# A change to a kernel

A Trainium2 kernel in raw Bass. Each change is traced through the code before it is run; then its result is given, and at the end why.

## The inputs

From the reference program:

~~~python
D_MODEL = 1024
BATCH = 1
SEQ = 512
DEPTH = 2
HEAD_DIM = 64
N_HEADS_DIL = 6
N_HEADS_DSA = 4
N_HEADS_MLA = 6
MIX_WIDTH = (N_HEADS_DIL + N_HEADS_DSA + N_HEADS_MLA) * HEAD_DIM
DILATIONS = ((128, 1), (512, 4), (2048, 16))
IDX_HEADS = 8
IDX_DIM = 64
DSA_TOPK = 256
Q_BLOCK = 128
MLA_Q_RANK = 256
MLA_KV_RANK = 128
MLA_NOPE = 64
MLA_ROPE = 32
MLA_V = 64
ROPE_THETA = 10000.0
N_BUCKETS = 32
MAX_DISTANCE = 2048
N_BIAS_HEADS = N_HEADS_DIL + N_HEADS_DSA
N_EXPERTS = 64
TOP_K = 8
EXPERT_FF = 256
SHARED_FF = 256
ROUTED_SCALE = 2.5
MOE_BLOCK = 128
DN_ALPHA = (2 * DEPTH) ** 0.25
DN_BETA = (8 * DEPTH) ** -0.25
LN_EPS = 1e-5
RMS_EPS = 1e-6
IN_SIZES = (
    N_HEADS_DIL * HEAD_DIM, N_HEADS_DIL * HEAD_DIM, N_HEADS_DIL * HEAD_DIM,
    N_HEADS_DSA * HEAD_DIM, N_HEADS_DSA * HEAD_DIM, N_HEADS_DSA * HEAD_DIM,
    IDX_HEADS * IDX_DIM, IDX_DIM, IDX_HEADS,
    MLA_Q_RANK, MLA_KV_RANK, MLA_ROPE,
)
VALUE_SEGMENTS = (2, 5)
IN_WIDTH = sum(IN_SIZES)
~~~

The reference program's inputs, by name, type and shape:

~~~text
x: float32 [1, 512, 1024]
positions: int32 [1, 512]
w_in: float32 [2, 1024, 2920]
mla_q_norm: float32 [2, 256]
mla_w_uq: float32 [2, 256, 576]
mla_kv_norm: float32 [2, 128]
mla_w_ukv: float32 [2, 128, 768]
w_out: float32 [2, 1024, 1024]
ln1_g: float32 [2, 1024]
ln1_b: float32 [2, 1024]
router_w: float32 [2, 1024, 64]
router_bias: float32 [2, 64]
exp_w1: float32 [2, 64, 1024, 256]
exp_w3: float32 [2, 64, 1024, 256]
exp_w2: float32 [2, 64, 256, 1024]
sh_w1: float32 [2, 1024, 256]
sh_w3: float32 [2, 1024, 256]
sh_w2: float32 [2, 256, 1024]
ln2_g: float32 [2, 1024]
ln2_b: float32 [2, 1024]
rel_bias: float32 [32, 10]
~~~

## The kernel

This version passes the check below. Parts that the changes do not touch are left out, as marked.

~~~python
import math
from contextlib import ExitStack
import numpy as np
import concourse.bass as bass
import concourse.mybir as mybir
from concourse.alu_op_type import AluOpType as ALU
F32 = mybir.dt.float32
I32 = mybir.dt.int32
F32R = mybir.dt.float32r
BF16 = mybir.dt.bfloat16
ACT = mybir.ActivationFunctionType
AX = mybir.AxisListType
P = 128
D, SEQ, DEPTH = 1024, 512, 2
NT = SEQ // P
KD = D // P
HD = 64
H_DIL, H_DSA, H_MLA = 6, 4, 6
DILATIONS = ((128, 1), (512, 4), (2048, 16))
H_IDX = 8
# ... lines 21 to 28 left out
SCALE = HD ** -0.5
# ... lines 30 to 32 left out
CAP = P
# ... lines 34 to 47 left out
CHUNKS = ((C_IW, REST_WIDTH // 2), (C_IW + REST_WIDTH // 2, REST_WIDTH // 2), (C_IK, HD), (C_IQ, 256), (C_IQ + 256, 256),
          (0, 256), (256, 256), (512, 256), (C_DV, 192), (C_DV + 192, 192),
          (C_SQ, 256), (C_SK, 256), (C_SV, 256))
CHUNK_MAX = 256
# ... lines 52 to 54 left out
PEN_AT = {1: 0, 2: 2 * P, 3: 5 * P}
# ... lines 56 to 89 left out
def _places():
    j, held = np.arange(CAP), np.zeros(CAP)
# ... lines 92 to 94 left out
    held[b6 * 64 + b5 * 32 + b4 * 16 + b3 * 8 + b2 * 4 + b1 * 2 + b0] = j
    return held
def _named(ctx, nc, names):
    return {n: ctx.enter_context(nc.semaphore(n)) for n in names.split()}
def _two_views(nc, ctx, name, shape):
    at = -(-nc.sbuf_base // 32) * 32
    loaded = ctx.enter_context(nc.sbuf_tensor(name, shape, F32))
    return loaded, nc.alloc_sbuf_tensor_at(name + "_lo", shape, F32R, offset=at)
# ... lines 103 to 108 left out
def _load_first_chunk(sp, d, sb, l, landed):
    w = d["w_in"][bass.ds(l, 1)].rearrange("o (p k) c -> p (o k) c", k=KD)
    c0, n = CHUNKS[0]
    sp.dma_start(sb["w_chunk"][:], w[:, :, c0:c0 + n]).then_inc(landed, 16)
def _setup(nc, d, sb):
    with ExitStack() as ctx:
        S = _named(ctx, nc, "consts_in x_in table_in positions_in bias_psum bias_row bias_row_out flip0_in flip1_in flip2_in flip3_in flip4_in mask_in bias_turned bias_out bias_stored "
# ... lines 116 to 128 left out
        ps = ctx.enter_context(nc.psum_tensor("ps_bias", [P, 2, 512], F32))
# ... lines 130 to 132 left out
        with nc.Block() as block:
# ... lines 134 to 164 left out
            def _(pe):
                pe.wait_ge(S["table_in"], 48)
                for c in range(2):
                    pe.matmul(ps[0:10, c, 0:half], raw[:], onehot[:, c * half:(c + 1) * half],
# ... lines 169 to 178 left out
            def _(dve):
                dve.wait_ge(S["table_in"], 48)
                for c in range(2):
                    dve.wait_ge(S["bias_psum"], c + 1)
                    dve.scalar_tensor_tensor(out=brow[:, c * half:(c + 1) * half], in0=ps[0:10, c, 0:half],
# ... lines 184 to 198 left out
                    i.then_inc(S["angle"], 1)
                    steps += 1
                    dve.wait_ge(S["angle"], steps)
                dve.wait_ge(S["angle"], steps)
                done(dve.tensor_scalar(turns[:], sines, 1.0 / (2 * math.pi), None, ALU.mult))
                done(dve.tensor_copy(turns_i[:], turns[:]))
                done(dve.tensor_copy(turns[:], turns_i[:]))
                c1 = 6.28125
                c2 = float(np.float32(round((2 * math.pi - c1) * 2 ** 21) / 2 ** 21))
                c3 = 2 * math.pi - c1 - c2
                for part in (c1, c2, c3):
                    done(dve.scalar_tensor_tensor(out=sines, in0=turns[:], scalar=-part, in1=sines,
                                                  op0=ALU.mult, op1=ALU.add))
                done(dve.tensor_scalar(ang[:, :, 0, :], sines, math.pi / 2, None, ALU.add))
                done(dve.tensor_scalar(turns[:], ang[:, :, 0, :], math.pi, -2 * math.pi, ALU.is_gt, ALU.mult))
                done(dve.tensor_tensor(ang[:, :, 0, :], ang[:, :, 0, :], turns[:], ALU.add))
                lim = 3.1415925
                dve.tensor_scalar(ang[:], ang[:], lim, -lim, ALU.min, ALU.max).then_inc(S["quarter"], 1)
            @block.scalar
            def _(act):
                act.wait_ge(S["quarter"], 1)
                act.activation(sb["rope"][:], ang[:], ACT.Sin).then_inc(S["sines"], 1)
                for h in range(10):
                    act.wait_ge(S["bias_turned"], h + 1)
                    act.copy(bias[:, h, :], ps_f[h % 4][:]).then_inc(S["bias_out"], 1)
        _restart(nc, S)
def _units():
    u = [("xT", k) for k in range(KD)]
# ... lines 227 to 236 stand in the diff
    return u
BANKS1 = 8
LOWER_AT = {(3, 8): 7, (2, 0): 8, (2, 10): 9, (1, 6): 10}
def _projections(nc, d, sb, l):
    units = _units()
    place = {x: i for i, x in enumerate(units)}
    chunk_of = {"rest": lambda x: x[1], "ik": lambda x: IK_CHUNK, "iq": lambda x: 3 + x[1] // 2,
                "dqk": lambda x: 5 + x[1] // 2, "dv": lambda x: 8 + x[1], "sqk": lambda x: 10 + x[1] // 2,
                "sv": lambda x: 12}
    last_use = {chunk_of[x[0]](x): u for u, x in enumerate(units) if x[0] in chunk_of}
# ... lines 247 to 253 stand in the diff
        w_lo = ctx.enter_context(nc.sbuf_tensor("w_lo", [P, 2, KD, CHUNK_MAX], F32R))
        xT_hi = ctx.enter_context(nc.sbuf_tensor("xT_hi", [P, KD, SEQ], F32R))
        xT_lo = ctx.enter_context(nc.sbuf_tensor("xT_lo", [P, KD, SEQ], F32R))
        w_uq = ctx.enter_context(nc.sbuf_tensor("w_uq", [P, 2, H_MLA * MQ], F32))
# ... lines 258 to 269 stand in the diff
        score = ctx.enter_context(nc.sbuf_tensor("score", [P, PEN_COLUMNS], F32))
        top8 = ctx.enter_context(nc.sbuf_tensor("top8", [P, 8], F32))
        ms = ctx.enter_context(nc.sbuf_tensor("ms", [P, 2, NT], F32))
        ps = [ctx.enter_context(nc.psum_tensor(f"pp{i}", [P, 512], F32)) for i in range(BANKS1)]
        x_sb = sb["x"]
        junk = score
        ident = sb["ident"][:]
        iw = lambda i, g: rest[:, i, g:g + 1]
        cq = rest[:, :, C_CQ - REST0:C_CKV - REST0]
        ckv = rest[:, :, C_CKV - REST0:C_KR - REST0]
        kraw = rest[:, :, C_KR - REST0:IN_WIDTH - REST0]
        cos, sin = sb["rope"][:, :, 0, :], sb["rope"][:, :, 1, :]
        with nc.Block() as block:
            @block.sync
            def _(sp):
                w = d["w_in"][bass.ds(l, 1)].rearrange("o (p k) c -> p (o k) c", k=KD)
                def chunk(c):
                    if c >= 2:
                        sp.wait_ge(S["w_lo"], c)
                    c0, n = CHUNKS[c]
                    sp.dma_start(wbuf[:, :, 0:n], w[:, :, c0:c0 + n]).then_inc(S["w_in"], 16)
                chunk(1)
                sp.dma_start(g_q[:], d["mla_q_norm"][bass.ds(l, 1)].rearrange("o (j p) -> p (o j)", p=P), allow_slow_non_contiguous=True).then_inc(S["small_in"], 16)
                sp.dma_start(g_kv[:], d["mla_kv_norm"][bass.ds(l, 1)].rearrange("o (j p) -> p (o j)", p=P), allow_slow_non_contiguous=True).then_inc(S["small_in"], 16)
                sp.dma_start(w_uq[:], d["mla_w_uq"][bass.ds(l, 1)].rearrange("o (j p) c -> p (o j) c", p=P)).then_inc(S["small_in"], 16)
                sp.dma_start(w_ukv[:].rearrange("p h a c -> p (h a c)"),
                             d["mla_w_ukv"][bass.ds(l, 1)].rearrange("o p c -> p (o c)")).then_inc(S["small_in"], 16)
                for c in range(2, len(CHUNKS)):
                    if c == len(CHUNKS) - 1:
                        sp.wait_ge(sb["out_stored"], (l + 1) * (16 * NT))
                    chunk(c)
            @block.tensor
            def _(pe):
                waited = set()
                for u, x in enumerate(units):
                    kind = x[0]
# ... lines 306 to 311 stand in the diff
                        pe.wait_ge(S["w_lo"], c + 1)
                        wc_hi, wc_lo = w_hi[:, c % 2], w_lo[:, c % 2]
                    if kind == "xT":
                        for t in range(NT):
                            mm = pe.transpose(out[:, t * P:(t + 1) * P], x_sb[:, t, x[1]::KD], ident)
                    elif kind in ("rest", "dv", "sv"):
                        t = x[-1]
                        n = CHUNKS[c][1]
                        rows = slice(t * P, (t + 1) * P)
                        for k in range(KD):
                            if x == ("rest", 0, 0):
                                pe.wait_ge(S["unit_out"], k + 1)
                                pe.wait_ge(S["xT_lo"], k + 1)
                            pe.matmul(out[:, 0:n], xT_hi[:, k, rows], wc_hi[:, k, 0:n], start=(k == 0), stop=False)
                            pe.matmul(out[:, 0:n], xT_hi[:, k, rows], wc_lo[:, k, 0:n], start=False, stop=False)
                            mm = pe.matmul(out[:, 0:n], xT_lo[:, k, rows], wc_hi[:, k, 0:n],
                                           start=False, stop=(k == KD - 1))
                    elif kind in ("ik", "iq", "dqk", "sqk"):
                        m = x[1] % 2 if kind != "ik" else 0
                        cols = slice(m * P, (m + 1) * P)
                        for k in range(KD):
                            pe.matmul(out[:, :], wc_hi[:, k, cols], xT_hi[:, k, :], start=(k == 0), stop=False)
                            pe.matmul(out[:, :], wc_hi[:, k, cols], xT_lo[:, k, :], start=False, stop=False)
                            mm = pe.matmul(out[:, :], wc_lo[:, k, cols], xT_hi[:, k, :],
                                           start=False, stop=(k == KD - 1))
                    elif kind in ("cqT", "ckvT"):
                        if x == ("cqT", 0):
                            pe.wait_ge(S["latent_ready"], 2 * NT)
                        for t in range(NT):
                            src = cq[:, t, x[1] * P:(x[1] + 1) * P] if kind == "cqT" else ckv[:, t, :]
# ... lines 342 to 352 stand in the diff
                            pe.wait_ge(S["unit_out"], place[("ckvT",)] + 1)
                            pe.wait_ge(S["small_in"], 64)
                        n = H_MLA * MQ // 2
                        for j in range(2):
                            mm = pe.matmul(out[:, 0:n], cqT[:, j, t * P:(t + 1) * P],
                                           w_uq[:, j, c2 * n:(c2 + 1) * n], start=(j == 0), stop=(j == 1))
                    elif kind == "kn":
                        mm = pe.matmul(out[0:HD, :], w_ukv[:, x[1], 0, :], ckvT[:, :], start=True, stop=True)
                    elif kind == "mv":
                        mm = pe.matmul(out[:, 0:H_MLA * HD].rearrange("p (h c) -> p h c", c=HD),
                                       ckvT[:, x[1] * P:(x[1] + 1) * P], w_ukv[:, :, 1, :],
                                       start=True, stop=True)
                    elif kind == "qT":
                        if x[1] == 0:
                            pe.wait_ge(S["q_roped"], 2)
                        for t in range(NT):
                            mm = pe.transpose(out[0:MQ, t * P:(t + 1) * P], q_tm[:, t, x[1], :], ident)
                    elif kind == "krT":
                        pe.wait_ge(S["k_roped"], 2)
                        pe.wait_ge(S["kr_zero"], 1)
                        for t in range(NT):
                            mm = pe.transpose(out[0:MQ, t * P:(t + 1) * P], kr[:, t, :], ident)
                    mm.then_inc(S["unit_made"], 1)
            def halves(c):
                n = CHUNKS[c][1]
                if c == IK_CHUNK:
                    twice = lambda w: w[:, c % 2, :, 0:2 * n].rearrange("p k (a c) -> p k a c", a=2)
                    return wbuf[:, :, 0:n].unsqueeze(2).to_broadcast([P, KD, 2, n]), twice(w_hi), twice(w_lo)
                raw = wbuf if c else sb["w_chunk"]
                return raw[:, :, 0:n], w_hi[:, c % 2, :, 0:n], w_lo[:, c % 2, :, 0:n]
            @block.scalar
            def _(act):
                def upper(c):
                    if c:
                        act.wait_ge(S["w_in"], 16 * c)
                    if c >= 2:
                        act.wait_ge(S["unit_made"], last_use[c - 2] + 1)
                    raw, hi, lo = halves(c)
                    act.copy(hi, raw).then_inc(S["w_hi"], 1)
                upper(0)
                for u, x in enumerate(units):
                    kind = x[0]
                    src = ps[u % BANKS1]
                    act.wait_ge(S["unit_made"], u + 1)
                    if kind == "xT":
                        o = act.copy(xT_hi[:, x[1], :], src[:, :])
                    elif kind == "rest":
# ... lines 400 to 408 stand in the diff
                        o = act.activation(cqT[:, x[1], :], src[:, :], ACT.Copy, scale=g_q[:, x[1]:x[1] + 1])
                    elif kind == "ckvT":
                        o = act.activation(ckvT[:, :], src[:, :], ACT.Copy, scale=g_kv[:, 0:1])
                    elif kind == "idx":
                        n = u - place[("idx", 3, 0)]
                        if n >= 2:
                            act.wait_ge(S["rel_used"], n - 1)
                        w = P * (x[1] + 1)
                        o = act.activation(rel[:, n % 2, 0:w], src[:, 0:w], ACT.Relu)
                    elif kind == "mq":
                        hh = H_MLA // 2
                        o = act.copy(q_tm[:, x[1], x[2] * hh:(x[2] + 1) * hh, :].rearrange("p h c -> p (h c)"),
                                     src[:, 0:hh * MQ])
                    elif kind == "kn":
                        o = act.copy(sb["mkT"][0:HD, x[1], :], src[0:HD, :])
                    elif kind == "mv":
                        o = act.copy(sb["mv"][:, x[1], :], src[:, 0:H_MLA * HD])
                    elif kind == "qT":
                        o = act.copy(sb["mqT"][0:MQ, x[1], :], src[0:MQ, :])
                    elif kind == "krT":
                        o = act.copy(sb["mkT"][HD:MQ, :, :],
                                     src[HD:MQ, :].unsqueeze(1).to_broadcast([ROPE, H_MLA, SEQ]))
                    elif kind == "dqk":
                        o = act.copy(sb["dqkT"][:, x[1], :], src[:, :])
                    elif kind == "dv":
                        o = act.copy(sb["dv"][:, x[2], x[1] * 192:x[1] * 192 + 192], src[:, 0:192])
                    elif kind == "sqk":
                        o = act.copy(sb["sqkT"][:, x[1], :], src[:, :])
                    elif kind == "sv":
                        o = act.copy(sb["sv"][:, x[1], :], src[:, 0:256])
                    o.then_inc(S["unit_out"], 1)
                    if u in split_after:
                        upper(split_after[u])
                    if x == ("rest", 1, NT - 1):
                        act.wait_ge(S["unit_out"], u + 1)
                        for t in range(NT):
                            if t:
# ... lines 446 to 452 left out
                        act.activation(ms[:], ms[:], ACT.Sqrt).then_inc(S["root"], 1)
            @block.vector
            def _(dve):
                steps = 0
                def step(i):
                    nonlocal steps
                    i.then_inc(S["dve_step"], 1)
                    steps += 1
                    dve.wait_ge(S["dve_step"], steps)
                def lower(c):
                    dve.wait_ge(S["w_hi"], c + 1)
                    raw, hi, lo = halves(c)
                    dve.tensor_tensor(lo, raw, hi.bitcast(F32), ALU.subtract).then_inc(S["w_lo"], 1)
                dve.memset(kr[:, :, 0:HD], 0.0).then_inc(S["kr_zero"], 1)
                lower(0)
                for k in range(KD):
                    dve.wait_ge(S["unit_out"], k + 1)
                    dve.tensor_tensor(xT_lo[:, k, :], ps[k][:], xT_hi[:, k, :].bitcast(F32), ALU.subtract
                                      ).then_inc(S["xT_lo"], 1)
                for c in range(1, 4):
                    lower(c)
                dve.wait_ge(S["squares"], 2 * NT)
                for j, n in enumerate((RQ, RKV)):
                    dve.tensor_scalar(ms[:, j, :], ms[:, j, :], 1.0 / n, RMS_EPS, ALU.mult, ALU.add
                                      ).then_inc(S["mean_squares"], 1)
                dve.wait_ge(S["root"], 1)
                step(dve.reciprocal(ms[:], ms[:]))
                for t in range(NT):
                    dve.tensor_scalar(cq[:, t, :], cq[:, t, :], ms[:, 0, t:t + 1], None, ALU.mult
# ... lines 482 to 489 stand in the diff
                    sc = score[:, PEN_AT[i]:PEN_AT[i] + w]
                    for g in range(H_IDX):
                        dve.wait_ge(S["unit_out"], place[("idx", i, g)] + 1)
                        if g == 0:
                            o = dve.tensor_scalar(sc, rel[:, n % 2, 0:w], iw(i, g), None, ALU.mult)
                        else:
                            dve.wait_ge(S["rel_used"], n)
                            o = dve.scalar_tensor_tensor(out=sc, in0=rel[:, n % 2, 0:w], scalar=iw(i, g),
                                                         in1=sc, op0=ALU.mult, op1=ALU.add)
                        o.then_inc(S["rel_used"], 1)
                        n += 1
                    dve.wait_ge(S["rel_used"], n)
                    diag = score[:, PEN_AT[i] + w - P:PEN_AT[i] + w]
                    step(dve.tensor_tensor(diag, diag, sb["mask"][:, SEQ - P:SEQ], ALU.add))
                for i in (3, 2, 1):
                    w = P * (i + 1)
                    sc = score[:, PEN_AT[i]:PEN_AT[i] + w]
                    for q in range(TOPK_KEYS // 8):
                        if (i, q) in LOWER_AT:
                            lower(LOWER_AT[i, q])
                        step(dve.max(top8[:], sc))
                        step(dve.match_replace(sc, top8[:], sc, TAKEN))
                    dve.tensor_scalar(sb["pen"][:, PEN_AT[i]:PEN_AT[i] + w], sc, TAKEN / 2, NEG, ALU.is_gt, ALU.mult)
                for c in range(11, len(CHUNKS)):
                    lower(c)
            @block.gpsimd
            def _(pool):
                steps = 0
# ... lines 518 to 523 left out
                def rope(lo, hi, out_lo, out_hi, c, s, r, done):
# ... lines 525 to 528 left out
                    pool.tensor_tensor(out_lo, out_lo, r[1], ALU.subtract).then_inc(done, 1)
# ... lines 530 to 533 left out
                pool.wait_ge(S["unit_out"], place[("rest", 1, NT - 1)] + 1)
                rope(kraw[:, :, 0:half], kraw[:, :, half:ROPE], kr[:, :, HD:HD + half], kr[:, :, HD + half:MQ],
                     cos, sin, [rot[:, j, :, 0, :] for j in range(2)], S["k_roped"])
                pool.wait_ge(S["unit_out"], place[("mq", NT - 1, 1)] + 1)
                bc = lambda a: a.unsqueeze(2).to_broadcast([P, NT, H_MLA, half])
                lo, hi = q_tm[:, :, :, NOPE:NOPE + half], q_tm[:, :, :, NOPE + half:MQ]
# ... lines 540 to 542 left out
def _attention(nc, d, sb, l):
    heads = ([("mla", h) for h in range(H_MLA)] + [("dil", h) for h in range(H_DIL)]
             + [("dsa", h) for h in range(H_DSA)])
    column = {"dil": 0, "dsa": H_DIL, "mla": H_DIL + H_DSA}
    units = [(kind, h, i) for kind, h in heads for i in range(NT)]
    NU = len(units)
    NS, NP, NTB = 3, 3, 2
    PADS = 4
    with ExitStack() as ctx:
        S = _named(ctx, nc, "scores_made logits_out probs_out turned probsT_out heads_made head_out "
# ... lines 553 to 568 left out
        at = PEN_AT
        def q_of(kind, h, i):
            cols = slice(i * P, (i + 1) * P)
# ... lines 572 to 580 left out
        def v_of(kind, h, j):
            return sb[{"dil": "dv", "dsa": "sv", "mla": "mv"}[kind]][:, j, h * HD:(h + 1) * HD]
        def bias_of(kind, h, i):
# ... lines 584 to 588 left out
            return dsa_bias[:, h, at[i]:at[i] + w]
        with nc.Block() as block:
# ... lines 591 to 597 left out
            def _(pe):
                def scores(u):
                    kind, h, i = units[u]
# ... lines 601 to 607 left out
                def turn(u):
                    kind, h, i = units[u]
# ... lines 610 to 613 left out
                def values(u):
                    kind, h, i = units[u]
# ... lines 616 to 619 left out
                    for j in range(i + 1):
                        mm = pe.matmul(ps_o[n % 2][:, i, 0:HD], probsT[:, u % NTB, j * P:(j + 1) * P],
                                       v_of(kind, h, j), start=(j == 0), stop=(j == i))
                    mm.then_inc(S["heads_made"], 1)
                scores(0)
                scores(1)
                for u in range(NU):
                    if u + 2 < NU:
                        scores(u + 2)
# ... lines 629 to 633 left out
            def _(dve):
                def head_out(n):
# ... lines 636 to 640 left out
                    c = (column[kind] + h) * HD
                    dve.tensor_tensor(o_sb[:, :, c:c + HD], ps_o[n % 2][:, :, 0:HD],
                                      recip[:, NT * n:NT * n + NT].unsqueeze(2).to_broadcast([P, NT, HD]),
                                      ALU.mult).then_inc(S["head_out"], 1)
                for u, (kind, h, i) in enumerate(units):
# ... lines 646 to 660 left out
            def _(act):
                def probs_t(u):
                    w = P * (units[u][2] + 1)
# ... lines 664 to 666 left out
                    act.copy(probsT[:, u % NTB, 0:w], ps_t[u % NTB][:, 0:w]).then_inc(S["probsT_out"], 1)
                for u, (kind, h, i) in enumerate(units):
# ... lines 669 to 678 left out
            def _(pool):
                def pad(n):
# ... lines 681 to 686 left out
                    a = HD * (h % 2)
                    src = sb["dqkT" if kind == "dil" else "sqkT"]
                    pool.tensor_copy(q_pad[a:a + HD, n % PADS, :], src[a:a + HD, h // 2, :]).then_inc(S["q_padded"], 1)
# ... lines 690 to 695 left out
                for h in range(H_DSA):
                    for i in range(1, NT):
                        w = P * (i + 1)
                        pool.tensor_tensor(dsa_bias[:, h, at[i]:at[i] + w], bias[:, H_DIL + h, SEQ - w:SEQ],
# ... lines 700 to 730 left out
def _mix_and_route(nc, d, sb, l):
    with ExitStack() as ctx:
        S = _named(ctx, nc, NORM_SEMS + " norm_in small_in shared_in oT_made oT_out mixed mix_read x1_ready x1_out x1T_made x1T_out "
                            "logits_made exps up_made silu_out gated out_hi out_lo oT_low rows_cleared hot_ready picked_made index_ready "
                            "rows0_in rows1_in rows2_in ahead_in mask_ready pos_made route_step tables square_in tokens")
        T = lambda name, shape, dt=F32: ctx.enter_context(nc.sbuf_tensor(name, shape, dt))
# ... lines 737 to 748 left out
        left, gate, place = sel, e, sel
# ... lines 750 to 752 left out
        ps = lambda name, shape: ctx.enter_context(nc.psum_tensor(name, shape, F32))
        ps_a, ps_mix, ps_x = ps("ps_a", [P, KD, P]), ps("ps_mix", [P, D]), ps("ps_x", [P, KD, P])
        ps_r, ps_c = ps("ps_r", [P, 2, NT, NE]), ps("ps_c", [P, 512])
        flat_a, flat_x = (q[:].rearrange("p k c -> p (k c)") for q in (ps_a, ps_x))
        early = SEQ - P
# ... lines 758 to 763 left out
        with nc.Block() as block:
            @block.sync
            def _(sp):
# ... lines 767 to 770 left out
                sp.dma_start(rb[:], row("router_bias", NE)).then_inc(S["small_in"], 16)
                sp.dma_start(rw[:], d["router_w"][bass.ds(l, 1)].rearrange("o (p k) e -> p (o k) e", k=KD)).then_inc(S["small_in"], 16)
                for j, name in enumerate(("sh_w1", "sh_w3")):
# ... lines 774 to 802 left out
            def _(pe):
# ... lines 804 to 810 left out
                def mix(t):
# ... lines 812 to 814 left out
                    for k in range(KD):
# ... lines 816 to 818 left out
                        for c in range(2):
                            out, cols = ps_mix[:, c * 512:(c + 1) * 512], slice(c * 512, (c + 1) * 512)
# ... lines 821 to 831 left out
                def router(t):
                    pe.wait_ge(S["x1T_out"], t + 1)
                    pe.wait_ge(S["small_in"], 32)
# ... lines 835 to 868 left out
                shared_up(0, 0, early)
                turn_x(NT - 1)
                pe.wait_ge(S["row_sum"], NT)
                shared_up(2, 0, early)
                router(NT - 1)
                shared_up(1, 0, early)
# ... lines 875 to 883 left out
                shared_up(3, 0, early)
                for q in (0, 2):
                    shared_up(q, early, SEQ).then_inc(S["up_made"], 1)
# ... lines 887 to 889 left out
                for q in (1, 3):
                    shared_up(q, early, SEQ).then_inc(S["up_made"], 1)
                pick(2)
            @block.scalar
            def _(act):
                def copy_o(t):
# ... lines 896 to 898 left out
                    act.copy(oT_hi[:, t % 2].rearrange("p k c -> p (k c)"), flat_a).then_inc(S["oT_out"], 1)
                def upper(q):
                    act.copy(w_out_hi[:, 2 * q:2 * q + 2, :], w_out[:, 2 * q:2 * q + 2, :]).then_inc(S["out_hi"], 1)
                def copy_x(t):
                    act.wait_ge(S["x1T_made"], t + 1)
                    act.copy(x1T[:, :, t * P:(t + 1) * P], ps_x[:]).then_inc(S["x1T_out"], 1)
# ... lines 905 to 925 left out
            def _(dve):
# ... lines 927 to 932 left out
                def lower_o(t):
                    dve.wait_ge(S["oT_out"], t + 1)
                    dve.tensor_tensor(oT_lo[:, t % 2].rearrange("p k c -> p (k c)"), flat_a,
                                      oT_hi[:, t % 2].rearrange("p k c -> p (k c)").bitcast(F32), ALU.subtract
                                      ).then_inc(S["oT_low"], 1)
                def lower(q):
                    dve.wait_ge(S["out_hi"], q + 1)
                    dve.tensor_tensor(w_out_lo[:, 2 * q:2 * q + 2, :], w_out[:, 2 * q:2 * q + 2, :],
                                      w_out_hi[:, 2 * q:2 * q + 2, :].bitcast(F32), ALU.subtract).then_inc(S["out_lo"], 1)
                lower(0)
                lower_o(0)
                lower(1)
                lower_o(1)
                lower(2)
                lower(3)
# ... lines 948 to 952 left out
                dve.tensor_tensor(parts[:, :, :, IDX_LOW], token, parts[:, :, :, IDX], ALU.subtract).then_inc(S["tokens"], 1)
# ... lines 954 to 968 left out
                dve.wait_ge(S["small_in"], 32)
# ... lines 970 to 982 left out
                for q in range(3):
                    step(dve.tensor_copy(parts[:, :, :, GATES + q], gate[:]))
                    if q < 2:
                        step(dve.tensor_tensor(gate[:], gate[:], parts[:, :, :, GATES + q], ALU.subtract))
                for t in range(NT):
                    o = dve.tensor_tensor_scan(place[:, t, :], mask[:, t, :], mask[:, t, :], 0.0, ALU.add, ALU.max)
                step(o)
                for t in range(NT):
                    o = dve.tensor_scalar(place[:, t, :], place[:, t, :], sb["row"][:, PLACE_AT + t:PLACE_AT + t + 1], None, ALU.add)
                step(o)
                step(dve.tensor_copy(parts[:, :, :, DEST], place[:]))
                dve.tensor_tensor(parts[:, :, :, DEST_LOW], place[:], parts[:, :, :, DEST], ALU.subtract).then_inc(S["tables"], 1)
# ... lines 995 to 998 left out
                step(dve.tensor_scalar(posm[:], posm[:], NOT_ROUTED, None, ALU.subtract))
# ... lines 1000 to 1033 left out
                step(dve.tensor_scalar(posm[:, :, 0:FIRST + 1], posm[:, :, 0:FIRST + 1], float(CAP), None, ALU.subtract))
# ... lines 1035 to 1072 left out
def _experts(nc, d, sb, l, last):
    with ExitStack() as ctx:
        S = _named(ctx, nc, "up0_in up1_in up2_in up3_in dn0_in dn1_in dn2_in dn3_in hot_ready picked_made index_ready "
# ... lines 1076 to 1078 left out
        T = lambda name, shape, dt=F32: ctx.enter_context(nc.sbuf_tensor(name, shape, dt))
# ... lines 1080 to 1102 left out
        with nc.Block() as block:
# ... lines 1104 to 1151 left out
            def _(pe):
# ... lines 1153 to 1171 left out
                def up(x, part):
# ... lines 1173 to 1180 left out
                    for k in range(HALF * part, HALF * part + HALF):
                        hi, lo = rowsT_hi[:, b, k, :], rowsT_lo[:, b, k, :]
                        w_hi, w_lo = w13_hi[:, :, k, :], w13_lo[x.slot][:, :, k, :]
                        pe.matmul(ps_up[b][0:CAP], hi, w_hi, start=(k == 0), stop=False)
                        pe.matmul(ps_up[b][0:CAP], hi, w_lo, start=False, stop=False)
                        mm = pe.matmul(ps_up[b][0:CAP], lo, w_hi, start=False, stop=(k == KD - 1))
# ... lines 1187 to 1195 left out
                def down(x):
# ... lines 1197 to 1201 left out
                    for c in range(2):
                        for j in range(2):
                            y_out, cols = ps_y[0:CAP, c * 512:(c + 1) * 512], slice(c * 512, (c + 1) * 512)
                            hi, lo = hiddenT_hi[:, b, j, :], hiddenT_lo[:, b, j, :]
                            w_hi, w_lo = w2_hi[:, b, j, cols], w2_lo[x.slot][:, j, cols]
                            pe.matmul(y_out, hi, w_hi, start=(j == 0), stop=False)
                            pe.matmul(y_out, hi, w_lo, start=False, stop=False)
                            mm = pe.matmul(y_out, lo, w_hi, start=False, stop=(j == 1))
# ... lines 1210 to 1225 left out
                def shared(t):
                    for c in range(2):
                        cols = slice(c * 512, (c + 1) * 512)
# ... lines 1229 to 1238 left out
            def _(dve):
                def hots(x):
# ... lines 1241 to 1248 left out
                    if x.n_at_least(FIRST + 2):
                        column = posm[:, :, bass.ds((x + -1).expert, 1)]
                        dve.wait_ge(S["hot_ready"], x.n - FIRST - 1)
                        dve.tensor_scalar(column, column, float(CAP), None, ALU.subtract).then_inc(S["shifted"], 1)
# ... lines 1253 to 1265 left out
                def up_lo(x, half):
                    k = slice(HALF * half, HALF * half + HALF)
                    dve.wait_ge(S["up_hi_b" if half else "up_hi_a"], x.n + 1)
                    dve.tensor_tensor(w13_lo[x.slot][:, :, k, :], w13[x.slot][:, :, k, :], w13_hi[:, :, k, :].bitcast(F32),
                                      ALU.subtract).then_inc(S["up_lo_b" if half else "up_lo_a"], 1)
                def dn_lo(x):
                    dve.wait_ge(S["dn_hi"], x.n + 1)
                    dve.tensor_tensor(w2_lo[x.slot], w2[x.slot], w2_hi[:, x.slot % 2].bitcast(F32), ALU.subtract
                                      ).then_inc(S["dn_lo"], 1)
                def rows_lo(x):
                    b = x.slot % 2
                    for half, k in enumerate((slice(0, HALF), slice(HALF, KD))):
                        dve.wait_ge(S["rows_hi_b" if half else "rows_hi_a"], x.n + 1)
                        o = dve.tensor_tensor(rowsT_lo[:, b, k, :], ps_t[:, k, 0:CAP], rowsT_hi[:, b, k, :].bitcast(F32),
                                              ALU.subtract)
                    o.then_inc(S["rows_lo"], 1)
                def hidden_lo(x):
                    b = x.slot % 2
                    dve.wait_ge(S["hidden_hi"], x.n + 1)
                    dve.tensor_tensor(hiddenT_lo[:, b], ps_h[:, 0:2, 0:CAP], hiddenT_hi[:, b].bitcast(F32), ALU.subtract
# ... lines 1286 to 1306 left out
            def _(act):
                def up_hi(x, half):
                    k = slice(HALF * half, HALF * half + HALF)
# ... lines 1310 to 1313 left out
                    act.copy(w13_hi[:, :, k, :], w13[x.slot][:, :, k, :]).then_inc(S["up_hi_b" if half else "up_hi_a"], 1)
                def dn_hi(x):
# ... lines 1316 to 1319 left out
                    act.copy(w2_hi[:, x.slot % 2], w2[x.slot]).then_inc(S["dn_hi"], 1)
                def rows_hi(x):
# ... lines 1322 to 1325 left out
                    act.copy(rowsT_hi[:, b, 0:HALF, :], ps_t[:, 0:HALF, 0:CAP]).then_inc(S["rows_hi_a"], 1)
                    act.copy(rowsT_hi[:, b, HALF:KD, :], ps_t[:, HALF:KD, 0:CAP]).then_inc(S["rows_hi_b"], 1)
                def hidden_hi(x):
# ... lines 1329 to 1331 left out
                    act.copy(hiddenT_hi[:, x.slot % 2], ps_h[:, 0:2, 0:CAP]).then_inc(S["hidden_hi"], 1)
# ... lines 1333 to 1364 left out
def _second_norm(nc, d, sb, l):
    with ExitStack() as ctx:
        S = _named(ctx, nc, NORM_SEMS + " first_in " + " ".join(f"y{t}a_in y{t}b_in y{t}c_in" for t in range(NT))
                   + " half_step half_summed summed x_ready")
        QUARTER, HALF = TOPK // 4, TOPK // 2
        T = lambda name, shape: ctx.enter_context(nc.sbuf_tensor(name, shape, F32))
# ... lines 1371 to 1376 left out
        ps = sb["ps_sum"]
        ident = sb["ident"][:]
        x = sb["x"]
        with nc.Block() as block:
# ... lines 1381 to 1393 left out
            def _(pe):
                halves = [slice(0, 512), slice(512, 1024)]
                for t in range(NT):
                    for part, slots in (("a", (HALF,)), ("b", range(QUARTER)), ("c", range(QUARTER, HALF))):
                        pe.wait_ge(S[f"y{t}{part}_in"], 16)
                        for cols in halves:
                            for s in slots:
                                mm = pe.matmul(ps[t][:, cols], ident, got[:, t, s, cols], start=False, stop=(s == HALF - 1))
# ... lines 1402 to 1408 left out
            def _(dve):
# ... lines 1410 to 1422 left out
                for t in range(NT):
                    if t + 1 < NT:
                        rest(t + 1)
                    dve.wait_ge(S["half_summed"], t + 1)
                    dve.wait_ge(S["summed"], t + 1)
                    dve.scalar_tensor_tensor(out=r[:, t % 2, :], in0=half[:, t % 2, :], scalar=1.0, in1=ps[t][:, :],
                                             op0=ALU.mult, op1=ALU.add, accum_out=st[:, 0, t:t + 1]
                                             ).then_inc(S["row_sum"], 1)
                    _norm_mean(dve, S, st, t)
                    _norm_centre(dve, S, r[:, t % 2, :], st, gain, x[:, t, :], t)
                    _norm_variance(dve, S, st, t)
                    _norm_scale(dve, S, st, shift, x[:, t, :], t, S["x_ready"])
        _restart(nc, S)
def trunk(nc, d, out):
    with ExitStack() as ctx:
        T = lambda name, shape, dt=F32: ctx.enter_context(nc.sbuf_tensor(name, shape, dt))
        d["x1_rows"] = nc.dram_tensor("x1_rows", [SEQ, D], F32).ap()
        d["y_rows"] = nc.dram_tensor("y_rows", [PLACES, D], F32).ap()
        d["bias_rows"] = nc.dram_tensor("bias_rows", [10, SPAN + 1], F32).ap()
        d["bias_tiles"] = nc.dram_tensor("bias_tiles", [P, 10, SEQ], F32).ap()
        sb = {"x": T("x_sb", [P, NT, D]),
              "mask": T("mask", [P, SEQ]), "ident": T("ident", [P, P]), "w_chunk": T("w_chunk", [P, KD, CHUNK_FIRST]),
              "row": T("row", [P, PLACE_AT + NT]), "rope": T("rope", [P, NT, 2, ROPE // 2]),
              "number": T("number", [P, CAP], BF16), "ones": T("ones", [P, CAP + PART], BF16), "laps_more": T("laps_more", [P, 1], I32)}
        sb["out_stored"] = ctx.enter_context(nc.semaphore("out_stored"))
        d["out"] = out
        _setup(nc, d, sb)
        with nc.Fori(0, DEPTH) as l:
            with ExitStack() as kept:
                with ExitStack() as routed:
# ... lines 1453 to 1458 stand in the diff
                               "mv": M("mv", [P, NT, H_MLA * HD]), "pen": M("pen", [P, PEN_COLUMNS])}
                        _projections(nc, d, sb, l)
                        sb |= {"posm": right("posm", [P, NT, NE]), "hot": right("hot", [P, 2, NT, CAP], BF16),
                               "index": right("index", [P, LAP, 2], I32), "gate": right("gate", [P, LAP])}
                        right("region", [P, NT * D + KD * D])
                        at = nc.sbuf_top
                        view = lambda name, shape, dt, offset: nc.alloc_sbuf_tensor_at(name, shape, dt, offset=at + offset)
                        behind = NT * D * 4
                        sb |= {"o": view("o_sb", [P, NT, D], F32, 0), "w_out": view("w_out_sb", [P, KD, D], F32, behind)}
                        w2_next, w13_next = [P, 2, 2, D], [P, 2, 2, KD, FF]
                        _attention(nc, d, sb, l)
                    sb["shared"] = kept.enter_context(nc.sbuf_tensor("shared", [P, 2, SEQ], F32))
                    sb["rows"] = kept.enter_context(nc.sbuf_tensor("rows", [P, SLOTS, D], F32))
                    sb["parts"] = routed.enter_context(nc.sbuf_tensor("parts", [P, NT, NE, PART], BF16))
                    for name, dt in (("", F32), ("_lo", F32R)):
                        sb["w13_next" + name] = view("w13_next" + name, w13_next, dt, behind)
                        sb["w2_next" + name] = view("w2_next" + name, w2_next, dt, 0)
                    w13 = _two_views(nc, routed, "w13", [P, 2, 2, KD, FF])
                    w2 = _two_views(nc, routed, "w2_first", [P, 2, D])
                    for name, up, down in zip(("", "_lo"), w13, w2):
                        sb["w13" + name] = [up[:, 0], up[:, 1], sb["w13_next" + name][:, 0], sb["w13_next" + name][:, 1]]
                        sb["w2" + name] = [down[:], sb["w2_next" + name][:, 0], sb["w2_next" + name][:, 1]]
                    sb["w_out_lo"] = view("w_out_lo", [P, KD, D], F32R, behind)
                    sb["w_out_hi"] = w13[1][:].rearrange("p s a k f -> p (s a k f)").rearrange("p (k c) -> p k c", k=KD)
                    sb["oT_lo"] = w2[1][:].rearrange("p j (k c) -> p (j k) c", c=P).rearrange("p (s k) c -> p s k c", s=2)
                    _mix_and_route(nc, d, sb, l)
                    more = nc.values_load(sb["laps_more"][0:1, 0:1], min_val=0, max_val=(MAX_PASSES - 1) * (NE // LAP))
                    more_laps = nc.alloc_registers("more_laps")
                    nc.regs_alu(more_laps, more, 0, op=ALU.max)
                    more = nc.snap(more_laps, min_val=0, max_val=(MAX_PASSES - 1) * (NE // LAP))
                    last = nc.snap(more + (NE // LAP - 1))
                    sb["ps_sum"] = [kept.enter_context(nc.psum_tensor(f"ps_sum{t}", [P, D], F32)) for t in range(NT)]
# ... lines 1491 to 1496 left out
_INS = ["x", "positions", "w_in", "mla_q_norm", "mla_w_uq", "mla_kv_norm", "mla_w_ukv", "w_out", "ln1_g", "ln1_b",
        "router_w", "router_bias", "exp_w1", "exp_w3", "exp_w2", "sh_w1", "sh_w3", "sh_w2", "ln2_g", "ln2_b", "rel_bias"]
def kernel(**inputs):
# ... lines 1500 to 1504 left out
    d = {n: nc.dram_tensor(n, a.shape, mybir.dt.from_np(a.dtype), kind="ExternalInput").ap() for n, a in arrays.items()}
# ... lines 1506 to 1509 left out
~~~

## The check

Each version is built for the chip and then run in the instruction-level simulator with its race detector on. The run must end, and the outputs must be finite and agree with the reference within bounds. A version can fail by a data race, a semaphore race, a deadlock, NaN or inf, wrong values, a read of memory that it has not written, or a refusal by the build. The simulator fills memory that was never written with NaN and refuses most reads of bytes that still belong to an earlier tile.

## Change 1, to the kernel above

~~~diff
--- before.py
+++ after.py
@@ -227,10 +227,12 @@
     u += [("rest", 0, t) for t in range(NT)] + [("rest", 1, t) for t in range(NT)]
     u += [("ik",)] + [("iq", m) for m in range(4)]
     u += [("cqT", j) for j in range(2)] + [("ckvT",)]
-    u += [("idx", i, g) for i in (3, 2, 1) for g in range(H_IDX)]
-    u += [("mq", t, c) for t in range(NT) for c in range(2)]
+    scores = [("idx", i, g) for i in (3, 2, 1) for g in range(H_IDX)]
+    latent = [("mq", t, c) for t in range(NT) for c in range(2)]
+    latent += [("kn", h) for h in range(H_MLA)] + [("mv", t) for t in range(NT)]
+    for n, x in enumerate(scores):
+        u += [x] + latent[n:n + 1]
     u += [("dqk", m) for m in range(6)]
-    u += [("kn", h) for h in range(H_MLA)] + [("mv", t) for t in range(NT)]
     u += [("qT", h) for h in range(H_MLA)] + [("krT",)]
     u += [("dv", c, t) for c in range(2) for t in range(NT)]
     u += [("sqk", m) for m in range(4)] + [("sv", t) for t in range(NT)]
@@ -247,7 +249,7 @@
     split_after = {last_use[c - 2]: c for c in range(2, len(CHUNKS))}
     split_after[place[("rest", 0, 1)]] = 1
     with ExitStack() as ctx:
-        S = _named(ctx, nc, "w_in w_hi w_lo xT_lo small_in unit_made unit_out rel_used "
+        S = _named(ctx, nc, "w_in w_hi w_lo xT_lo small_in unit_made unit_out rel_used iq_hi iq_lo ik_low "
                             "squares mean_squares root latent_ready dve_step q_roped k_roped pool_step kr_zero rest_zero")
         wbuf = ctx.enter_context(nc.sbuf_tensor("wbuf", [P, KD, CHUNK_MAX], F32))
         w_hi = ctx.enter_context(nc.sbuf_tensor("w_hi", [P, 2, KD, CHUNK_MAX], F32R))
@@ -258,12 +260,11 @@
         w_ukv = ctx.enter_context(nc.sbuf_tensor("w_ukv", [P, H_MLA, 2, HD], F32))
         g_q = ctx.enter_context(nc.sbuf_tensor("g_q", [P, 2], F32))
         g_kv = ctx.enter_context(nc.sbuf_tensor("g_kv", [P, 1], F32))
-        ikT = ctx.enter_context(nc.sbuf_tensor("ikT", [P, SEQ], F32))
+        iq_at, ik_hi, ik_lo = sb["iq_stacks"], sb["ik_hi"], sb["ik_lo"]
         rest = ctx.enter_context(nc.sbuf_tensor("rest", [P, NT, IN_WIDTH - REST0], F32))
         cqT = ctx.enter_context(nc.sbuf_tensor("cqT", [P, 2, SEQ], F32))
         ckvT = ctx.enter_context(nc.sbuf_tensor("ckvT", [P, SEQ], F32))
         q_tm = ctx.enter_context(nc.sbuf_tensor("q_tm", [P, NT, H_MLA, MQ], F32))
-        iqT = q_tm[:].rearrange("p t h c -> p (t h c)")[:, 0:4 * SEQ].rearrange("p (m s) -> p m s", m=4)
         rot = ctx.enter_context(nc.sbuf_tensor("rot", [P, 2, NT, H_MLA, ROPE // 2], F32))
         kr = ctx.enter_context(nc.sbuf_tensor("kr", [P, NT, MQ], F32))
         rel = ctx.enter_context(nc.sbuf_tensor("rel", [P, 2, SEQ], F32))
@@ -306,6 +307,11 @@
                     out = ps[u % BANKS1]
                     if u >= BANKS1:
                         pe.wait_ge(S["unit_out"], u - BANKS1 + 1)
+                        held = units[u - BANKS1]
+                        if held[0] == "ik":
+                            pe.wait_ge(S["ik_low"], 1)
+                        if held[0] == "iq":
+                            pe.wait_ge(S["iq_lo"], held[1] + 1)
                     if kind in chunk_of and chunk_of[kind](x) not in waited:
                         c = chunk_of[kind](x)
                         waited.add(c)
@@ -342,11 +348,14 @@
                             mm = pe.transpose(out[:, t * P:(t + 1) * P], src, ident)
                     elif kind == "idx":
                         i, g = x[1:]
+                        w = P * (i + 1)
                         if x == ("idx", 3, 0):
-                            pe.wait_ge(S["unit_out"], place[("iq", 3)] + 1)
-                        a = HD * (g % 2)
-                        mm = pe.matmul(out[:, 0:P * (i + 1)], iqT[a:a + HD, g // 2, i * P:(i + 1) * P],
-                                       ikT[a:a + HD, 0:P * (i + 1)], start=True, stop=True)
+                            pe.wait_ge(S["ik_low"], 1)
+                        if i == NT - 1 and g % 2 == 0:
+                            pe.wait_ge(S["iq_lo"], g // 2 + 1)
+                        queries = iq_at[:, g, (i - 1) * P:i * P]
+                        pe.matmul(out[:, 0:w], queries, ik_hi[:, 0:w], start=True, stop=False)
+                        mm = pe.matmul(out[:, 0:w], queries, ik_lo[:, 0:w], start=False, stop=True)
                     elif kind == "mq":
                         t, c2 = x[1:]
                         if x == ("mq", 0, 0):
@@ -400,9 +409,10 @@
                         c0, n = CHUNKS[x[1]]
                         o = act.copy(rest[:, x[2], c0 - REST0:c0 - REST0 + n], src[:, 0:n])
                     elif kind == "ik":
-                        o = act.copy(ikT[:, :], src[:, :])
+                        o = act.copy(ik_hi[:, :], src[:, :])
                     elif kind == "iq":
-                        o = act.copy(iqT[:, x[1], :], src[:, :])
+                        act.copy(iq_at[0:HD, 2 * x[1], :], src[0:HD, P:SEQ]).then_inc(S["iq_hi"], 1)
+                        o = act.copy(iq_at[HD:P, 2 * x[1] + 1, :], src[HD:P, P:SEQ])
                     elif kind == "cqT":
                         if x[1] == 0:
                             act.wait_ge(S["small_in"], 64)
@@ -482,8 +492,23 @@
                                       ).then_inc(S["latent_ready"], 1)
                     dve.tensor_scalar(ckv[:, t, :], ckv[:, t, :], ms[:, 1, t:t + 1], None, ALU.mult
                                       ).then_inc(S["latent_ready"], 1)
-                for c in range(4, 7):
-                    lower(c)
+                def lower_iq(m):
+                    u = place[("iq", m)]
+                    low, high, src = slice(0, HD), slice(HD, P), ps[u % BANKS1]
+                    dve.wait_ge(S["unit_out"], u + 1)
+                    dve.wait_ge(S["iq_hi"], m + 1)
+                    dve.tensor_tensor(iq_at[high, 2 * m, :], src[low, P:SEQ], iq_at[low, 2 * m, :].bitcast(F32), ALU.subtract)
+                    dve.tensor_tensor(iq_at[low, 2 * m + 1, :], src[high, P:SEQ], iq_at[high, 2 * m + 1, :].bitcast(F32),
+                                      ALU.subtract).then_inc(S["iq_lo"], 1)
+                dve.wait_ge(S["unit_out"], place[("ik",)] + 1)
+                dve.tensor_tensor(ik_lo[:], ps[place[("ik",)] % BANKS1][:], ik_hi[:].bitcast(F32), ALU.subtract).then_inc(S["ik_low"], 1)
+                lower(4)
+                lower_iq(0)
+                lower_iq(1)
+                lower(5)
+                lower_iq(2)
+                lower_iq(3)
+                lower(6)
                 n = 0
                 for i in (3, 2, 1):
                     w = P * (i + 1)
@@ -1453,6 +1478,10 @@
                     right = lambda name, shape, dt=F32: routed.enter_context(nc.sbuf_tensor(name, shape, dt, side="right"))
                     with ExitStack() as mixer:
                         M = lambda name, shape: mixer.enter_context(nc.sbuf_tensor(name, shape, F32))
+                        at = -(-nc.sbuf_base // 32) * 32
+                        early = lambda name, shape, offset: nc.alloc_sbuf_tensor_at(name, shape, F32R, offset=at + offset)
+                        sb |= {"iq_stacks": early("iq_stacks", [P, H_IDX, SEQ - P], 0), "ik_hi": early("ik_hi", [P, SEQ], 6 * SEQ * 4),
+                               "ik_lo": early("ik_lo", [P, SEQ], 7 * SEQ * 4)}
                         sb |= {"dqkT": M("dqkT", [P, 6, SEQ]), "sqkT": M("sqkT", [P, 4, SEQ]),
                                "dv": M("dv", [P, NT, H_DIL * HD]), "sv": M("sv", [P, NT, H_DSA * HD]),
                                "mqT": M("mqT", [P, H_MLA, SEQ]), "mkT": M("mkT", [P, H_MLA, SEQ]),
~~~

### Trace

1. The diff, hunk by hunk.
- `_units`: each of the first 18 `idx` units is now followed by one unit of `latent` (8 mq, 6 kn, 4 mv).
- Semaphores: `iq_hi`, `iq_lo` and `ik_low` are added.
- Buffers: `ikT` and the `iqT` view of `q_tm` go. `iq_stacks`, `ik_hi` and `ik_lo` come from `sb`.
- PE bank reuse: extra waits where the bank's previous holder is ik or iq.
- PE `idx`: two full-K F32R matmuls per unit.
- ACT `ik`/`iq`: evacuation into the F32R stacks, `iq_hi` incremented by the first half.
- DVE: `lower_iq` and the ik low part are interleaved with `lower(4)`, `lower(5)` and `lower(6)`.
- `trunk`: three views at the coming `dqkT`/`sqkT` addresses.

2. Unit numbers. xT takes 0–7, rest 8–15, ik is 16, iq is 17–20, cqT 21–22 and ckvT 23. Then idx(3,0)=24, mq(0,0)=25, idx(3,1)=26, mq(0,1)=27, idx(3,2)=28. Score k sits at 24+2k for k up to 18, since latent has 18 entries. Scores 19 to 23 are 61, 62, 63, 64 and 65. All 18 latent units are placed, because 24 scores exceed 18.

3. Are the views sized for their places? `iq_stacks` is 8·384·4 = 12288 bytes per partition, exactly `6 * SEQ * 4`. `ik_hi` covers 12288–14336 and `ik_lo` 14336–16384. `dqkT` is 12288 bytes and `sqkT` the next 8192, so the views stay inside those two. ACT writes `dqkT` only after `act.wait_ge(S["unit_made"], u + 1)` for a dqk unit, which follows every idx unit. The Trainium skill's TensorE page says MATMULs start and complete in program order, so all stack reads are over by then. The overlay closes on that wait.

4. Are all stack bytes written before PE reads them? For even head 2m, ACT writes rows 0:64 and DVE rows 64:128. For odd head 2m+1, ACT writes rows 64:128 and DVE rows 0:64. Columns P:SEQ give 384, and i from 1 to 3 reads `(i - 1) * P:i * P`, inside 384. PE waits `iq_lo >= g // 2 + 1` at i=3. DVE increments it on the second of its two subtractions, and its FIFO orders the first before it. `ik_lo` is covered by `ik_low`. The product is (q_hi+q_lo)·k_hi plus (q_hi+q_lo)·k_lo, since ik is duplicated in both halves by `halves`. The operands pair one PSUM input with one SBUF input at partition starts 0 or 64. No fault is shown there.

5. PSUM reuse. Unit 24 reuses bank 0 from ik and waits `ik_low >= 1`. Unit 25 holds iq(0)'s bank and waits `iq_lo >= 1`. Unit 28 holds iq(3)'s bank and waits `iq_lo >= 4`. DVE reads each bank only after `unit_out` has passed u+1, hence after ACT's read. These accesses are ordered.

6. Do the `lower` calls reach their chunks? `lower(4)` needs `upper(4)`, issued after chunk 2's last use, ik. Its DMA needs `w_lo >= 4`, given by lowers 0–3. `lower(5)` needs `upper(5)`, after iq(1), which DVE passes in `lower_iq(1)`. iq(2) needs `w_lo >= 5`, already given by `lower(4)`. `lower(6)` needs `upper(6)`, after iq(3). There is no cycle here. mq(0,0) waits for ckvT's evacuation at unit 23, and kn and mv come later still, so their inputs are present.

7. Which printed code depends on idx units being consecutive? ACT's idx branch, which no hunk changes:
`n = u - place[("idx", 3, 0)]`
`if n >= 2: act.wait_ge(S["rel_used"], n - 1)`
`rel[:, n % 2, 0:w]`.
DVE has its own count: `n = 0`, `n += 1` per score, reading `rel[:, n % 2, 0:w]`. The question is whether the two counts still agree.

8. Run by hand.
- k=0, u=24: ACT n=0, no wait, writes slot 0. DVE n=0 reads slot 0, and `rel_used` becomes 1.
- u=25, mq(0,0): an ACT copy, no `rel_used` wait.
- k=1, u=26: ACT n=2, waits `rel_used >= 1`, met. It writes slot 2 % 2 = 0. DVE n=1 waits `unit_out >= 27` and `rel_used >= 1`, then reads slot 1, which nothing in this block has written. `rel_used` becomes 2.
- k=2, u=28: ACT n=4, waits `rel_used >= 3`. DVE at n=2 waits `unit_out >= place[("idx", 3, 2)] + 1` = 29, which only ACT's copy of unit 28 gives.
ACT waits for a third increment, and DVE cannot give it before ACT passes unit 28. No other printed line increments `rel_used`. The cycle closes on every schedule.

9. Do the others help? PE runs ahead at most eight banks, until `unit_out >= u - 7` stops it; at u=36 it needs 29. SP waits for further lowers behind the stuck DVE. GpSimd waits for the last mq's evacuation. Everything stands still in the first layer.

10. The slot 1 read at k=1 comes earlier than the stop. `rel` lies high in SBUF, after the mixer tensors, `w_hi`/`w_lo` and `xT_hi`/`xT_lo`, so it plausibly holds fill NaN in layer 0, and `sc` would take NaN. Whether the simulator stops at such an intermediate value is not shown; if it does not, the run goes on to the hang two scores later. A later trip shows the same mismatch: k=18 at u=60 would ask for `rel_used >= 35` after 18 scores.

11. Weighing. The stacks, banks and lowers hold. The untouched `n = u - place[("idx", 3, 0)]` no longer counts scores after the interleave. It makes ACT ask for a third `rel_used` while only two scores can have been consumed, so a hang at unit 28 is certain. The preceding read of unwritten `rel` slot 1 is the competing first report, as NaN or an unwritten read. The forecast is a deadlock between ScalarE and VectorE.

Verdict before the run: it deadlocks (chance of passing: 2 in 100).

### Result

The version read memory that it had not written, or went out of bounds.

~~~text
RuntimeError: Attempt to read data for sbuf tensor rel (id: 53) accessed memory that's uninitialized
~~~

## Trying a fix

Steps 8 and 10 hold. The message names `rel`, whose slot 1 DVE reads at unit 26 while ScalarE's distance 26 - 24 = 2 picked slot 0. ScalarE must count scores as DVE does, so both slot and `rel_used` wait follow; id 53 is only the tensor's number.

~~~diff
--- before.py
+++ after.py
@@ -421,5 +421,5 @@
                         o = act.activation(ckvT[:, :], src[:, :], ACT.Copy, scale=g_kv[:, 0:1])
                     elif kind == "idx":
-                        n = u - place[("idx", 3, 0)]
+                        n = (NT - 1 - x[1]) * H_IDX + x[2]
                         if n >= 2:
                             act.wait_ge(S["rel_used"], n - 1)
~~~

The index runs 0 to 23 in the order 3, 2, 1 of the score loop, equal to DVE's `n`. Score 1 fills slot 1, and score 2 waits for one use, which score 0 gives. No buffer or semaphore is added. The later waits go by `place` or `last_use`, which follow the new order. What remains is a fault past this stop, in the overlay on `dqkT` and `sqkT` or in the numerical bounds; neither shows in the printed code. Chance of passing: 88 in 100.

The patched version passed the check.

The run confirms that the patch cures the fault: the check passes, with the read of slot 1 and the stall both gone. The try's "Steps 8 and 10 hold" is too broad: step 8 holds, and of step 10 that the read of slot 1 precedes the stall and that the mismatch returns at score 18, but not that the hang comes "two scores later". It does not show how a chip behaves, since the patched version was not run on one. Nothing of the change is given up, neither the interleaving nor the stacks, and no wait is added: only the index, and with it the count that the existing wait asks for, changes.

## Why change 1 failed

The deciding rule comes from the code: writer and reader must choose the same slot for the same score, and the wait that guards a slot's reuse must count in the same unit as its increments. In the kernel before the change the idx units were consecutive, so `u - place[("idx", 3, 0)]` was the score number.

By the code a chip would be harmed too (not run): VectorE would take stale bytes, and at score 2 ScalarE would wait for a third `rel_used` that cannot come.

The trace in hindsight. Steps 7 and 8 found the cause. Steps 10 and 11 misranked it. Step 10 said "Whether the simulator stops at such an intermediate value is not shown", treating the read only as a possible NaN source. The check's own text lists "a read of memory that it has not written" as a failure, and step 8 already had VectorE reading slot 1 at score 1, before the stall at score 2. VectorE reaches its wait for score 2 only after it has issued that read, and nothing that the stall holds back is needed for the read. Step 11 nevertheless called the later fault certain and the earlier one "competing".

Step 10 is also wrong that the hang comes "two scores later": score 1 is unit 26 and score 2 is unit 28, one score apart.

The hang of step 8 is by the code a second effect of the same wrong index, which the failing run did not reach.

To carry over. When other units are interleaved into a list, recheck every index computed as a difference of list positions against the reader's own counter, for buffer slot and semaphore threshold alike. If the mismatch gives both an unwritten read and a stall, forecast the one the reader's queue meets first.
